# A change to a kernel

A Trainium2 kernel in Tile. Each change is traced through the code before it is run; then its result is given, and at the end why.

## The inputs

From the reference program:

~~~python
D_MODEL = 1024
BATCH = 1
SEQ = 128
DEPTH = 1
DEC_BATCH = 1
DEC_SEQ = 512
PAST_LEN = 128
GRID_W = 64
NA_HEADS = 8
HEAD_DIM = 64
NA_WIDTH = NA_HEADS * HEAD_DIM
WIN_R = 8
WIN_C = 16
ROPE_BASE = 10000.0
DN_HEADS = 8
DN_DK = 64
DN_DV = 64
DN_QK_WIDTH = DN_HEADS * DN_DK
DN_V_WIDTH = DN_HEADS * DN_DV
DN_CONV_CH = 2 * DN_QK_WIDTH + DN_V_WIDTH
CONV_W = 5
CHUNK = 64
D_FF = 4 * D_MODEL
N_MOD = 6
EPS = 1e-6
NEG_INF = -1e30
IN_SIZES = (NA_WIDTH, NA_WIDTH, NA_WIDTH, DN_CONV_CH, 2 * DN_HEADS, 2 * DN_HEADS, DN_V_WIDTH, D_MODEL, D_MODEL)
IN_COLS = 3 * NA_WIDTH + DN_CONV_CH + 4 * DN_HEADS + DN_V_WIDTH + 2 * D_MODEL
kernel_name = 'neighbourhood_deltanet_flow_step'
_drawn_inputs = setup_inputs
def setup_inputs(seed: int = 0) -> dict:
    key = jax.random.key(seed)
    ks = jax.random.split(key, 24)
    f32 = jnp.float32
    def nrm(k, shape, s):
        return jax.random.normal(k, shape, f32) * s
    dt = jnp.exp(jax.random.uniform(ks[16], (DEPTH, 2, DN_HEADS), f32, math.log(1e-3), math.log(1e-1)))
    return {
        'x_prompt': nrm(ks[0], (BATCH, SEQ, D_MODEL), 1.0),
        'x_sample': nrm(ks[1], (DEC_BATCH, DEC_SEQ, D_MODEL), 1.0),
        'c': nrm(ks[2], (DEC_BATCH, D_MODEL), 1.0),
        'cache_na_k': nrm(ks[3], (DEC_BATCH, DEPTH, NA_HEADS, PAST_LEN, HEAD_DIM), 1.0),
        'cache_na_v': nrm(ks[4], (DEC_BATCH, DEPTH, NA_HEADS, PAST_LEN, HEAD_DIM), 1.0),
        'state_delta': nrm(ks[5], (DEC_BATCH, DEPTH, 2, DN_HEADS, DN_DK, DN_DV), DN_DK ** -0.5),
        'c_ctx': nrm(ks[6], (D_MODEL,), 1.0),
        'w_ada': nrm(ks[7], (DEPTH, D_MODEL, N_MOD * D_MODEL), 0.5 * D_MODEL ** -0.5),
        'b_ada': nrm(ks[8], (DEPTH, N_MOD * D_MODEL), 0.02),
        'norm_pre1': 1.0 + nrm(ks[9], (DEPTH, D_MODEL), 0.05),
        'norm_post1': 1.0 + nrm(ks[10], (DEPTH, D_MODEL), 0.05),
        'norm_pre2': 1.0 + nrm(ks[11], (DEPTH, D_MODEL), 0.05),
        'norm_post2': 1.0 + nrm(ks[12], (DEPTH, D_MODEL), 0.05),
        'w_in': nrm(ks[13], (DEPTH, D_MODEL, IN_COLS), D_MODEL ** -0.5),
        'conv_w': nrm(ks[14], (DEPTH, CONV_W, DN_CONV_CH), CONV_W ** -0.5),
        'a_log': jnp.log(jax.random.uniform(ks[15], (DEPTH, 2, DN_HEADS), f32, 1.0, 16.0)),
        'dt_bias': dt + jnp.log(-jnp.expm1(-dt)),
        'dn_norm': 1.0 + nrm(ks[17], (DEPTH, DN_DV), 0.05),
        'na_rpb': nrm(ks[18], (DEPTH, NA_HEADS, 2 * WIN_R - 1, 2 * WIN_C - 1), 0.02),
        'w_ao': nrm(ks[19], (DEPTH, NA_WIDTH, D_MODEL), NA_WIDTH ** -0.5),
        'w_do': nrm(ks[20], (DEPTH, DN_V_WIDTH, D_MODEL), DN_V_WIDTH ** -0.5),
        'w_out': nrm(ks[21], (DEPTH, D_MODEL, D_MODEL), D_MODEL ** -0.5),
        'w_ff1': nrm(ks[22], (DEPTH, D_MODEL, D_FF), D_MODEL ** -0.5),
        'w_ff2': nrm(ks[23], (DEPTH, D_FF, D_MODEL), D_FF ** -0.5),
    }
def setup_inputs(seed=0):
    import zlib
    import numpy as np
    out = dict(_drawn_inputs(seed))
    spreads = {}
    factors = {'norm_post1': 3.523,
     'norm_pre2': 3.638,
     'norm_post2': 4.072,
     'dn_norm': 3.936,
     'na_rpb': 200.0,
     'cache_na_k': 2.699}
    for name, (base, spread) in spreads.items():
        noise = np.random.default_rng([zlib.crc32(name.encode()), seed]).standard_normal(out[name].shape)
        drawn = base * np.exp(spread * noise) if base else spread * noise
        out[name] = __import__('jax').numpy.asarray(drawn.astype(out[name].dtype))
    for name, factor in factors.items():
        out[name] = (out[name] * factor).astype(out[name].dtype)
    return out
~~~

## The kernel

This version passes the check below. Parts that the changes do not touch are left out, as marked.

~~~python
from contextlib import ExitStack
import numpy as np
import concourse.bass as bass
import concourse.tile as tile
from concourse import mybir
from concourse._compat import with_exitstack
F32 = mybir.dt.float32
F32R = mybir.dt.float32r
BF16 = mybir.dt.bfloat16
I32 = mybir.dt.int32
AF = mybir.ActivationFunctionType
ALU = mybir.AluOpType
AX = mybir.AxisListType
PSUM = bass.MemoryType.PSUM
P = 128
D = 1024
KT = 8
T = 640
HP = 4
EPS = 1e-6
# ... lines 21 to 27 stand in the diff
    p = np.arange(128)
    loc = p % 64
    same = (p[:, None] // 64) == (p[None, :] // 64)
    f64 = np.arange(64)
# ... lines 32 to 56 left out
    for i, parts in enumerate(packs):
        off = 0
        out = []
        for n, a in parts:
            a = np.asarray(a, np.float32)
            _CW[n] = (i, off, a.shape[1])
            off += a.shape[1]
            out.append(a)
        res.append(np.ascontiguousarray(np.concatenate(out, 1)))
# ... lines 66 to 82 left out
def body(ctx: ExitStack, tc: tile.TileContext, I, O, dbg=None):
    nc = tc.nc
    dbg = dbg or {}
    V, S, G, PE = nc.vector, nc.scalar, nc.gpsimd, nc.tensor
# ... lines 87 to 89 left out
    cpool = ctx.enter_context(tc.tile_pool(name="cpool", bufs=1))
    wpool = ctx.enter_context(tc.tile_pool(name="wpool", bufs=4))
    pp = ctx.enter_context(tc.tile_pool(name="pp", bufs=2, space=PSUM))
    def ps_mm():
        return pp.tile([P, 512], F32, tag="mm", name="ps_mm", bufs=2)
# ... lines 95 to 105 left out
    nc.scalar.dma_start(cst[0], I["consts0"])
# ... lines 107 to 114 left out
        V.tensor_scalar(i, x.bitcast(I32), 1, None, op0=ALU.logical_shift_right)
# ... lines 116 to 128 left out
        raw = pool[0].tile([P, 1024], F32, tag=tag, name="raw", bufs=pool[1])
# ... lines 130 to 132 left out
    def split(raw, kt, n, pool=None, eng=V):
        pool = pool or wpool
        hi = pool.tile([P, 1024], F32R, tag="whi", name="whi")
        lo = pool.tile([P, 1024], F32R, tag="wlo", name="wlo")
        S.copy(hi, raw)
        eng.tensor_tensor(lo, raw, hi.bitcast(F32), op=ALU.subtract)
        return [x.rearrange("p (k n) -> p k n", k=kt) for x in (hi, lo)]
    def load_w(src, kt, n, pool=None, eng=V):
        return split(load_raw(src), kt, n, pool, eng)
# ... lines 142 to 148 left out
    def mm3(out, pairs):
        n = len(pairs)
        for i, (ah, al, bh, bl) in enumerate(pairs):
# ... lines 152 to 157 left out
    mod1 = cpool.tile([P, 2, 8, 2], F32, tag="mod1", name="mod1")
    mod2 = cpool.tile([P, 2, 8, 2], F32, tag="mod2", name="mod2")
    g_d = tc.dram_tile([2, 2, D], F32, name="g_d")
    with tc.tile_pool(name="small0", bufs=1) as sp0:
        c2 = sp0.tile([P, 16], F32, tag="c2", name="c2")
        nc.scalar.dma_start(c2, I["c2"])
        nc.scalar.dma_start(b_ada, I["b_ada_c"])
        nc.scalar.dma_start(npre, I["norm_pre_c"])
        th0 = sp0.tile([P, 16], F32, tag="th0", name="th0")
        S.activation(th0, c2, AF.Tanh, scale=0.5)
        V.memset(csl, 0.0)
        V.scalar_tensor_tensor(th0, th0, 1.0, c2, op0=ALU.add, op1=ALU.mult)
        V.tensor_scalar(csl[:, :, 0:2], th0.rearrange("p (k r) -> p k r", r=2), 0.5, None, op0=ALU.mult)
    def ada_rows(c, pool):
        raws = [load_raw(I["w_ada"][c, :, i * 1024 : i * 1024 + 1024], tag=t).rearrange("p (k n) -> p k n", k=4)
                for i, t in enumerate(("whi", "wlo") if pool is gp else ("raw", "raw"))]
        ps = ps_mm()
        for k in range(KT):
            g = k % 4
            PE.matmul(ps[32 * g : 32 * g + 32, :256], csl[:, k, :], raws[k // 4][:, g, :],
                      start=(k < 4), stop=(k >= 4), tile_position=(0, 32 * g))
# ... lines 179 to 186 stand in the diff
        V.tensor_scalar(dst[:, 0, kk], pc[:, 0:2], b_ada[:, bcol + kk : bcol + kk + 1], None, op0=ALU.add)
# ... lines 188 to 195 stand in the diff
        for i, x in enumerate((gb, gn)):
            nc.sync.dma_start(x, I["gate_c"][which, j, i])
        V.tensor_tensor(gb, gb, pc[:2, :256], op=ALU.add)
        V.tensor_tensor(gb, gb, gn, op=ALU.mult)
        nc.sync.dma_start(g_d[which, :, j * 256 : j * 256 + 256], gb)
    def gate_bcast(which, pool):
        gB = pool.tile([P, 2, D], F32, tag="gB", name="gB", bufs=1)
        for r in range(2):
            nc.scalar.dma_start(gB[:, r], g_d[which, r : r + 1, :].to_broadcast([P, D]))
# ... lines 205 to 210 left out
    gp = gctx.enter_context(tc.tile_pool(name="gp", bufs=3, side="right", reuse_waits="tile"))
    rctx = ExitStack()
    tk = rctx.enter_context(tc.tile_pool(name="tk", bufs=1))
    ba = tk.tile([P, 5, 32], F32, tag="ba", name="ba")
    kqS = tk.tile([P, 2, HP, 644], F32, tag="kqS", name="kqS")
    kt = tk.tile([P, 5, 512], F32, tag="kt", name="kt")
    vt = tk.tile([P, 5, 512], F32, tag="vt", name="vt")
# ... lines 218 to 222 left out
    EgS = tk.tile([P, 10, 2, 4], F32, tag="EgS", name="EgS")
    SX = tk.tile([P, 10, 6, 8], F32, tag="SX", name="SX")
    rq2 = tk.tile([P, 10, 8], F32, tag="rq2", name="rq2")
    z_d = tc.dram_tile([P, 5, 512], F32, name="z_d")
    qk_d = tc.dram_tile([HP, 2, P, T], F32, name="qk_d")
# ... lines 228 to 235 left out
    with tc.tile_pool(name="xp", bufs=1, side="right") as xp:
        xh = [kqS.rearrange("p i a c -> p (i a c)")[:, i * 2560 : i * 2560 + 2560].rearrange("p (t c) -> p t c", t=5)
              for i in range(2)]
        xTs = [y.rearrange("p t c -> p (t c)").rearrange("p (k c) -> p k c", k=4) for y in (vt, kt)]
        xT = [y[:, k] for y in xTs for k in range(4)]
        rawp[:] = [xp, 6]
        with tc.manual_schedule(engines={mybir.EngineType.SP}):
            for t in range(5):
                for i in range(2):
                    nc.sync.dma_start(xh[i][:, t], I["x"][t, :, i * 512 : i * 512 + 512])
            ss = xp.tile([P, 5, 2], F32, tag="ss", name="ss")
            for a, b in ((0, 2), (2, 4), (4, 5)):
                for t in range(a, b):
                    for i in range(2):
                        sq = xp.tile([P, 512], F32, tag="xsq", name="xsq", bufs=2)
                        S.activation(sq, xh[i][:, t], AF.Square, accum_out=ss[:, t, i : i + 1])
                ms = xp.tile([P, 2], F32, tag="ms", name="ms", bufs=2)[:, : b - a]
                V.tensor_tensor(ms, ss[:, a:b, 0], ss[:, a:b, 1], op=ALU.add)
                V.tensor_scalar(ms, ms, 1.0 / D, EPS, op0=ALU.mult, op1=ALU.add)
                rr = newton_rsqrt(xp, ms, b - a, f"rr{a}")
# ... lines 256 to 264 left out
            AHEAD = 2
            for kk in range(KT + AHEAD):
                if kk in (1, 5):
# ... lines 268 to 274 stand in the diff
                if k % 2 == 0:
                    zh, zl = split(zw[k // 2], 2, 512, eng=G)
                hf = xp.tile([P, T], F32, tag="sq", name="hf", bufs=3)
                for r, sl in ((0, slice(0, 128)), (1, slice(128, 640))):
                    S.activation(hhi[:, k, sl], xT[k][:, sl], AF.Identity,
                                 scale=mod1[:, 1, k, r : r + 1], bias=mod1[:, 0, k, r : r + 1])
                    V.tensor_scalar(hf[:, sl], xT[k][:, sl], mod1[:, 1, k, r : r + 1], mod1[:, 0, k, r : r + 1],
# ... lines 282 to 289 left out
            nc.sync.dma_start(cst[1], I["consts1"])
            nc.sync.dma_start(dnw, I["dn_norm_b"])
            nc.sync.dma_start(ab[:, 0:32], I["a_dt"])
            nc.sync.dma_start(cw, I["conv_c"])
# ... lines 294 to 303 left out
    behind.append(lastd[0])
    for t in range(5):
# ... lines 306 to 308 left out
        S.activation(zt, ps, AF.Tanh, scale=0.5)
        V.scalar_tensor_tensor(zz, zt, 1.0, ps, op0=ALU.add, op1=ALU.mult)
        G.tensor_tensor(zz, zz, dnw, op=ALU.mult)
        nc.scalar.dma_start(z_d[:, t], zz)
    wba = cv.tile([P, KT, 32], F32, tag="wba", name="wba")
    with tc.issue_after(lastd[0]):
        nc.sync.dma_start(wba, I["w_ba"])
    baT = cv.tile([P, T], F32, tag="baT", name="baT")
    for half in range(2):
        a, w = HALVES[half]
        ps = ps_mm()
        for k2 in range(2):
            for i, y in enumerate((hhi, hlo)):
# ... lines 322 to 337 left out
    V.tensor_scalar(t1, t1, 1.0, None, op0=ALU.add)
# ... lines 339 to 341 left out
    S.activation(t2, t2, AF.Exp, scale=-1.0)
    V.tensor_scalar(t3, t2, 2.0, None, op0=ALU.add)
    V.reciprocal(t3, t3)
    V.tensor_tensor(t2, t2, t3, op=ALU.mult)
    V.tensor_tensor(t3, t2, t2, op=ALU.mult)
# ... lines 347 to 349 left out
        V.tensor_tensor(po, po, t3, op=ALU.mult)
        V.tensor_scalar(po, po, 2.0 / n, None, op0=ALU.add)
    V.tensor_tensor(po, po, t2, op=ALU.mult)
    V.scalar_tensor_tensor(po, t1, 0.0, po, op0=ALU.max, op1=ALU.add)
# ... lines 354 to 356 left out
    V.tensor_tensor(glo, gg, ghi.bitcast(F32), op=ALU.subtract)
# ... lines 358 to 373 left out
    for hq in range(2):
        hs = slice(64 * hq, 64 * hq + 64)
# ... lines 376 to 392 left out
    o, _ = _CW["h0"][1:]
    halves2 = cst[1][:, o + 127 : o + 129]
    for x in range(3):
# ... lines 396 to 431 left out
        if x < 2:
# ... lines 433 to 435 left out
            if x == 0:
                for y in (SF, SB):
                    G.tensor_copy(y[:, :, 5], rs)
                continue
            bb = bp.rearrange("p t (e h) -> p e t h", e=2)
            for d in range(2):
                G.tensor_tensor(bb[:, d], beta[:, :, 8 * d : 8 * d + 8], rs, op=ALU.mult)
            G.tensor_copy(SB[:, :, 4], bb[:, 1])
            for d in range(2):
                G.tensor_tensor(bb[:, d], bb[:, d], rs, op=ALU.mult)
            G.tensor_tensor(SF[:, :, 4], s4.rearrange("p (t h) -> p t h", t=5), rs, op=ALU.mult)
            G.tensor_copy(SF[:, :, 0], bb[:, 0])
            G.tensor_tensor(SF[:, :, 1], bb[:, 0], E4[:, 1], op=ALU.mult)
            G.tensor_tensor(SB[:, :, 2], bb[:, 1], E4[:, 2], op=ALU.mult)
            for par in range(2):
                sl = slice(64 * par, 64 * par + 64)
                G.tensor_copy(SX[sl, par : par + 9 : 2], SF[sl])
                G.tensor_copy(SX[sl, 1 - par], SB[sl, 0])
                G.tensor_copy(SX[sl, 3 - par : 10 - par : 2][:, ::-1], SB[sl, 1:5])
            V.scalar_tensor_tensor(rq2, SX[:, :, 5], 4.0 / 64, SX[:, :, 5], op0=ALU.mult, op1=ALU.mult)
    cbx.close()
    cvx.close()
    dump("vt", vt)
    od_d = tc.dram_tile([HP, P, T], F32, name="od_d")
    o_d = tc.dram_tile([5, P, 512], F32, name="o_d")
    gt_d = tc.dram_tile([16, P, T], F32, name="gt_d")
    dctx = ExitStack()
    dpx = ExitStack()
    dp = dpx.enter_context(tc.tile_pool(name="dp", bufs=1, side="right", reuse_waits="tile"))
    dn = dctx.enter_context(tc.tile_pool(name="dn", bufs=1, reuse_waits="tile"))
    rawp[:] = [gp, 2]
    idb = dn.tile([P, 128], BF16, tag="idb", name="idb")
    V.tensor_copy(idb, ident)
    negb = dn.tile([P, 2, 64], BF16, tag="negb", name="negb")
    V.tensor_copy(negb[:, 0], C("neg_up"))
    V.tensor_copy(negb[:, 1], C("neg_lo"))
    YZb = [[dn.tile([P, 512], F32, tag=f"YZ{d}{i}", name=f"YZ{d}{i}") for i in range(2)] for d in range(2)]
# ... lines 473 to 475 left out
    def bch(ap):
        return ap.unsqueeze(2).to_broadcast([P, 8, 64])
    def bcm(name):
        return C(name).unsqueeze(1).to_broadcast([P, 8, 64])
    def h8(ap):
        return ap.rearrange("p (h d) -> p h d", h=8)
    def tmp(name):
        return dp.tile([P, 512], F32, tag="tmp", name=name, bufs=2)
    def transpose4(src, out, ps=None):
        ps = ps_tp() if ps is None else ps
        for hp in range(HP):
            PE.transpose(ps[:, hp * 128 : hp * 128 + 128], src[:, hp * 128 : hp * 128 + 128], ident)
        S.copy(out.rearrange("p a b -> p (a b)"), ps)
    def decay(m, d, mv, stat, lower):
        ps = ps_tb() if (m, d) == (0, 1) else ps_tp()
        for i, g in enumerate((ghi, glo)):
            W = dp.tile([P, 512], F32R, tag="W", name="W", bufs=2)
            G.tensor_tensor(h8(W), bcm(mv), bch(g.bitcast(F32)[:, m, d * 8 : d * 8 + 8]), op=ALU.mult)
            PE.matmul(ps, MR[stat], W, start=(i == 0), stop=False)
        PE.matmul(h8(ps), idb, negb[:, lower].unsqueeze(1).to_broadcast([P, 8, 64]), start=False, stop=True)
# ... lines 496 to 500 left out
    HS = [slice(0, 64), slice(64, 128)]
    def grams(m):
        res = [ps_tp().rearrange("p (i a d) -> p i a d", i=2, a=4) for hq in range(2)]
        for hp in range(HP):
            for par in range(2):
                a = TS[m] + 64 * par
                for hq, hs in enumerate(HS):
                    PE.matmul(res[hq][HS[par], :, hp], kqS[hs, 0, hp, a : a + 64], kqS[hs, :, hp, a : a + 64], start=True, stop=True)
        return res
    QD = [slice(32 * i, 32 * i + 32) for i in range(4)]
# ... lines 511 to 517 stand in the diff
            known = m in seen
            if not known:
                seen.add(m)
            Dm = decay(m, d, "mv_le" if d == 0 else "mv_lt", "m_gt" if d == 0 else "m_ge", 0)
# ... lines 522 to 527 stand in the diff
                if known:
                    nc.scalar.dma_start(gst.rearrange("p q i a d -> p (q i a d)"), gr_d[m - 1])
                    gr = [gst[:, hq] for hq in range(2)]
                else:
                    gr = grams(m)
                    if mf != mb:
                        for hq in range(2):
                            S.copy(gst[:, hq], gr[hq])
                        nc.scalar.dma_start(gr_d[m - 1], gst.rearrange("p q i a d -> p (q i a d)"))
            for hq in range(2):
                V.tensor_tensor(hq_view(U[:, d])[:, hq], gr[hq][:, 0], hq_view(DB)[:, hq], op=ALU.mult)
            kq = dn.tile([P, 512], F32, tag="KQD", name=f"KQD{d}", bufs=4)
# ... lines 540 to 545 stand in the diff
        for b in range(1, 4):
            V.scalar_tensor_tensor(Ud, U5[:, b], C("blk")[:, b : b + 1], Ud, op0=ALU.mult, op1=ALU.add)
        V.tensor_tensor(Ud, Ud, C("s16").unsqueeze(1).to_broadcast([P, 16, 16]), op=ALU.mult)
        Y = dp.tile([P, 16, 16], F32, tag="Yd", name="Yd")
        V.tensor_copy(Y, C("i16").unsqueeze(2).to_broadcast([P, 16, 16]))
        for q in range(15, 0, -1):
            w = 16 - q
            tq = dp.tile([P, 16, 16], F32, tag="tq", name="tq")
            V.stream_shuffle(tq[:, q:, :].rearrange("p c u -> p (c u)"), Y[:, q:, :].rearrange("p c u -> p (c u)"),
# ... lines 555 to 567 stand in the diff
            for qd in range(4):
                c0 = h * 64 + 32 * (qd % 2)
                PE.matmul(pg_[QD[qd], u * 32 : u * 32 + 32], U[32 * qd : 32 * qd + 16, d, c0 : c0 + 32],
# ... lines 571 to 584 stand in the diff
            for par in range(2):
                r1, r2 = QD[2 * par], QD[2 * par + 1]
                PE.matmul(pg2[r2, u * 32 : u * 32 + 32], U[r1, d, h * 64 + 32 : h * 64 + 64], Zp[r1, u], start=True, stop=True,
                          tile_position=(64 * par, 64 * par + 32))
        Gm = dp.tile([P, 16, 32], F32, tag="Gm", name="Gm")
# ... lines 590 to 595 stand in the diff
                r1, r2 = QD[2 * par], QD[2 * par + 1]
                PE.matmul(pc2[r1, h * 32 : h * 32 + 32], Gm[r2, h], Yp[r2, h], start=True, stop=True,
                          tile_position=(64 * par + 32, 64 * par))
                PE.matmul(pc2[r2, h * 32 : h * 32 + 32], Yp[r2, 8 + h], Gm[r2, 8 + h], start=True, stop=True,
                          tile_position=(64 * par + 32, 64 * par + 32))
        YZ = [YZb[d][buf] for d in range(2)]
        for qd in range(4):
            c0 = 32 * (qd % 2)
            V.tensor_copy(h8(YZ[0])[QD[qd], :, c0 : c0 + 32], Yp[QD[qd], 0:8])
            S.copy(h8(YZ[1])[QD[qd], :, c0 : c0 + 32], Zp[QD[qd], 8:16])
        for par in range(2):
# ... lines 607 to 626 stand in the diff
                for hp in range(HP):
                    for d in range(2):
                        a = TS[m[d]] + ts[d].start
                        for hq, hs in enumerate(HS):
                            PE.matmul(ps[hq][ts[d], i, hp], kqS[hs, i, hp, a : a + 64], St[hs, d, hp], start=True, stop=True)
            kS = dn.tile([P, 512], F32, tag="kS", name="kS", bufs=1)
# ... lines 633 to 680 stand in the diff
        else:
            S.copy(ot, o1)
        if first:
# ... lines 684 to 693 stand in the diff
        V.tensor_tensor(s8, s8, rq2, op=ALU.mult)
        V.tensor_scalar(s8, s8, EPS, None, op0=ALU.add)
        rs = newton_rsqrt(dn, s8, 8, "fo")
        V.tensor_tensor(rs, rs, rq, op=ALU.mult)
        zt = dn.tile([P, 512], F32, tag="fzt", name="fzt")
        for sl, mm in hv:
# ... lines 700 to 705 stand in the diff
            a = TILES[mm][0]
            nc.scalar.dma_start(od_d[:, :, a + sl.start : a + sl.stop].rearrange("a p t -> p a t"), oT[:, :, sl])
    def fill_v(c):
        w = load_tok(I["w_v"][c], 256)
        cs = slice(c * 256, c * 256 + 256)
        for t in range(5):
            ps = ps_mm()
            mm3(ps[:, :256], tok_pairs(t, w))
            vv = gp.tile([P, 320], F32, tag="gth", name="vv")
            S.copy(vv[:, :256], ps[:, :256])
# ... lines 716 to 721 stand in the diff
        for half in range(2):
            ps = ps_mm()
            mm3(ps[:, :320], feat_pairs(whi, wlo, half))
            vv = gp.tile([P, 320], F32, tag="gth", name="qk")
            S.activation(vv, ps[:, :320], AF.Copy, scale=(-0.125 if mi == 0 else 1.0))
# ... lines 727 to 732 stand in the diff
            th = gp.tile([P, 320], F32, tag="gth", name="gth")
            ps = ps_mm()
# ... lines 735 to 783 stand in the diff
    rctx.close()
    lctx = ExitStack()
    mctx = ExitStack()
    mb = mctx.enter_context(tc.tile_pool(name="mb", bufs=1, reuse_waits="tile"))
    brh = [None, mb.tile([P, HP, T], F32R, tag="aoh", name="aoh")][::-1]
    brl = [None, mb.tile([P, HP, T], F32R, tag="aol", name="aol")][::-1]
    dop = mb.tile([P, KT, T], F32, tag="dop", name="dop")
# ... lines 791 to 793 left out
    with (
        tc.tile_pool(name="at0", bufs=2, side="right", reuse_waits="tile") as at0,
        tc.tile_pool(name="at", bufs=2, side="right", reuse_waits="tile") as at,
    ):
# ... lines 798 to 807 left out
        nc.scalar.dma_start(rope, I["rope"])
        ckT = at0.tile([P, HP, 128], F32, tag="ckT", name="ckT", bufs=1)
        nc.scalar.dma_start(ckT, I["ckT"])
        cvt = at0.tile([P, 512], F32, tag="cvt", name="cvt", bufs=1)
        nc.scalar.dma_start(cvt, I["cv"])
# ... lines 813 to 817 left out
        swap = [16 + i for i in range(16)] + list(range(16))
        bi, bth = [0, 1], [None, None]
        for hp in range(HP):
# ... lines 821 to 823 left out
            for mi in range(2):
# ... lines 825 to 829 left out
                if mi == 0:
                    qb = at0.tile([P, T], F32, tag="qb", name="qb")
                    S.copy(qb[:, 0:128], x[:, 0:128])
                    G.tensor_tensor(x[:, 128:640], x[:, 128:640], rope[:, 0:512], op=ALU.mult)
# ... lines 834 to 836 left out
                else:
                    G.tensor_tensor(x[:, 128:640], x[:, 128:640], rope[:, 0:512], op=ALU.mult)
# ... lines 839 to 841 left out
            for b in range(5):
# ... lines 843 to 845 left out
                sps = [ps_tp() for _ in range(2)]
                if b < 4:
                    for hs, ps in zip(hh, sps):
                        kg = kT[hs, 128:640].rearrange("p (r c) -> p r c", r=8)
                        lq = qb[hs, 128 + 128 * b : 256 + 128 * b]
                        PE.matmul(ps[:, 0:256].rearrange("p (r c) -> p r c", r=8), lq, kg[:, :, W0[b] : W0[b] + 32], start=True, stop=True)
                    for hs, ps in zip(hh, sps):
                        PE.matmul(ps[:, 256:384], qb[hs, 128 + 128 * b : 256 + 128 * b], ckT[hs, hp, :], start=True, stop=True)
                else:
                    for hs, ps in zip(hh, sps):
                        PE.matmul(ps[:, :128], qb[hs, 0:128], kT[hs, 0:128], start=True, stop=True)
                pTs = []
                for hq, ps in enumerate(sps):
                    h = 2 * hp + hq
                    st = at.tile([P, 8], F32, tag="st", name="st", bufs=4)
                    pr = at.tile([P, 384], F32, tag="pr", name="pr", bufs=3)
                    if b < 4:
                        if b != 2:
                            bt = bias[bi[hq]]
                            bi[hq] = (bi[hq] + 2) % 4
                            nc.scalar.dma_start(bt[:, 0:256], I["bias"][h, (0, 1, 1, 2)[b]])
                            G.tensor_scalar(bt[:, 0:256], bt[:, 0:256], -1.0, None, op0=ALU.mult)
                            bth[hq] = bt
                        s = at.tile([P, 384], F32, tag="s", name="s")
                        V.tensor_tensor_reduce(s, ps[:, 0:384], bth[hq], 1.0, 3.0e38, ALU.add, ALU.min, st[:, 0:1])
                    else:
                        V.tensor_reduce(st[:, 0:1], ps[:, :128], axis=AX.X, op=ALU.min)
                        s = ps[:, :128]
                    S.activation(pr[:, :nk], s, AF.Exp, bias=st[:, 0:1], scale=-1.0, accum_out=st[:, 1:2])
                    V.reciprocal(st[:, 2:3], st[:, 1:2])
                    V.tensor_scalar(pr[:, :nk], pr[:, :nk], st[:, 2:3], None, op0=ALU.mult)
                    pt = ps_st(hq)
                    for j in range(nj):
                        PE.transpose(pt[:, j * 128 : j * 128 + 128], pr[:, j * 128 : j * 128 + 128], ident)
                    pT = at.tile([P, 384], F32, tag="pT", name="pT", bufs=3)
                    S.copy(pT[:, :nk], pt[:, :nk])
                    pTs.append(pT)
                po_ = ps_st(2) if b % 2 else ps_tb()
                for j in range(nj):
                    for hq, (hs, pT) in enumerate(zip(hh, pTs)):
                        h = 2 * hp + hq
# ... lines 887 to 892 left out
                        PE.matmul(po_[hs, :128], vv, pT[:, j * 128 : j * 128 + 128], start=(j == 0), stop=(j == nj - 1))
                if b < 4:
                    oh, ol, ov = oh_g[:, b], ol_g[:, b], po_[:, :128].rearrange("p (r c) -> p r c", r=8)
                else:
# ... lines 897 to 903 stand in the diff
    octx = ExitStack()
    wo = []
    def load_wo(n, pool):
        for _ in range(n):
            i = len(wo) // 4
            hi, lo = load_w(I["w_out"][i // 2, :, i % 2 * 1024 : i % 2 * 1024 + 1024], 4, 256, pool)
            wo.extend((hi[:, j], lo[:, j]) for j in range(4))
    if True:
        brh[1] = mc.tile([P, HP, T], F32R, tag="doh", name="doh")
        brl[1] = mc.tile([P, HP, T], F32R, tag="dol", name="dol")
        for hp in range(HP):
# ... lines 915 to 918 left out
        for i in (1, 0):
            if i == 0:
                mcx.close()
                gctx.close()
# ... lines 923 to 928 left out
            for c in range(4):
                whi, wlo = load_w(I["w_br"][i, c], HP, 256)
                if i == 0 and c == 3:
                    load_wo(3, woA)
                for mi in range(2):
# ... lines 934 to 936 left out
                    for t0, t1 in TG:
                        sl = slice(t0 * 128, t1 * 128)
                        w = (t1 - t0) * 128
                        ps = ps_mm()
                        mm3(ps[:, :w], [(whi[:, k, mi * 128 : mi * 128 + 128], wlo[:, k, mi * 128 : mi * 128 + 128],
                                         brh[i][:, k, sl], brl[i][:, k, sl]) for k in range(HP)])
                        ga, da = g[:, sl], dop[:, j, sl]
                        V.scalar_tensor_tensor(da if i else ga, ga, 1.0, ps[:, :w], op0=ALU.add, op1=ALU.mult)
                        if i == 0:
                            mh, ml = mhi[:, t0:t1, j], mlo[:, t0:t1, j]
                            G.tensor_tensor(da, da, ga, op=ALU.add)
                            S.copy(mh, by_tile(da))
                            V.tensor_tensor(ml, by_tile(da), mh.bitcast(F32), op=ALU.subtract)
    mctx.close()
    hctx.close()
# ... lines 952 to 954 left out
    with (
        octx,
        tc.tile_pool(name="woB", bufs=5, side="right", reuse_waits="tile") as woB,
        tc.tile_pool(name="my", bufs=2, reuse_waits="tile") as my,
    ):
        gB1 = gate_bcast(0, my)
        load_wo(5, woB)
        for t in range(5):
            r = 0 if t == 0 else 1
            x1 = my.tile([P, D], F32, tag="x1", name="x1")
            nc.scalar.dma_start(x1, I["x"][t])
# ... lines 966 to 978 left out
            for i in range(2):
                sl = slice(i * 512, i * 512 + 512)
# ... lines 981 to 1036 left out
    def ff1(g):
# ... lines 1038 to 1043 left out
        def prod(raw, B, ps, first=True):
# ... lines 1045 to 1059 left out
        def done(out, op=ALU.min):
# ... lines 1061 to 1077 left out
        G.tensor_tensor(S2, A12, S2, op=ALU.add)
# ... lines 1079 to 1098 left out
        res = {"pr": fprompt(c, [fa.tile([P, 4, 128], F32R, tag="pr" + n, name="pr" + n, bufs=2) for n in "hl"])}
# ... lines 1100 to 1133 left out
        def prod(name, w, ps, dst, first=True, new=False):
# ... lines 1135 to 1156 left out
        G.tensor_tensor(T2, B21, T2, op=ALU.add)
# ... lines 1158 to 1160 left out
        prompt(1, split(B12, 2, 512, eng=G), b22)
# ... lines 1162 to 1195 left out
    with tc.tile_pool(name="fin", bufs=2, side="right", reuse_waits="tile") as fin_:
        gB2 = gate_bcast(1, fin_)
        w = {(kh, nh): split(w2_raw(7, kh, nh), 2, 512) for nh in range(2) for kh in range(2)}
        for blk in (None, (0, 0), (1, 0), (0, 1), (1, 1)):
            r = 0 if blk is None else 1
            if blk is None:
                parts = [(slice(0, 128), 0, slice(0, 128))]
                y = [R[4][:, n] for n in range(2)]
                lhs = [[x[:, k] for x in fpr] for k in range(4)]
            else:
                th, pair = blk
                parts = [(slice(64 * j, 64 * j + 64), 1 + 2 * pair + j, slice(64 * th, 64 * th + 64)) for j in range(2)]
# ... lines 1208 to 1228 left out
            for i in range(2):
                sl = slice(i * 512, i * 512 + 512)
# ... lines 1231 to 1235 left out
def _layout(i):
# ... lines 1237 to 1272 left out
    st = i["state_delta"][0, 0]
# ... lines 1274 to 1293 left out
def kernel(**inputs):
# ... lines 1295 to 1298 left out
    arrays, I, O = {}, {}, {}
    for n, v in a.items():
        arrays[f"in_{n}_dram"] = v
        I[n] = nc.dram_tensor(f"in_{n}_dram", v.shape, mybir.dt.from_np(v.dtype), kind="ExternalInput").ap()
    for n, s in _OUT.items():
        O[n] = nc.dram_tensor(f"out_{n}_dram", s, F32, kind="ExternalOutput").ap()
# ... lines 1305 to 1310 left out
    st = np.asarray(r["out_st_dram"]).reshape(2, 64, 8, 64).transpose(0, 2, 1, 3).reshape(1, 1, 2, 8, 64, 64)
# ... lines 1312 to 1318 left out
~~~

## The check

Each version is built for the chip and then run in the instruction-level simulator with its race detector on. The run must end, and the outputs must be finite and agree with the reference within bounds. A version can fail by a data race, a semaphore race, a deadlock, NaN or inf, wrong values, a read of memory that it has not written, or a refusal by the build. The simulator fills memory that was never written with NaN and refuses most reads of bytes that still belong to an earlier tile. Tile gives a tile its slot at its first write; tiles of one tag take their slots in the order in which the code first writes them, while other ready work may be reordered; a deadlock over slots is found when the kernel is built.

## Change 1, to the kernel above

~~~diff
--- before.py
+++ after.py
@@ -21,7 +21,7 @@
 NEG = -1e30
 TILES = [(0, 128), (128, 128), (256, 128), (384, 128), (512, 128)]
 HALVES = [(0, 320), (320, 320)]
-FILL = "qvmvmqmaqmmqggmmgqaq.gamgagq...aag.gggggg.q.g...aga...g..."
+FILL = ("qv", "vqmqmqmqmqmqmqmgmgagagagagagagaggagggggg")
 PAIRS = [(0, 0), (1, 4), (2, 3), (3, 2), (4, 1)]
 _CW = {}
 def _const_arrays():
@@ -179,8 +179,7 @@
         rows = pool.tile([P, 256], F32, tag="gth", name="adarow", bufs=3)
         S.copy(rows, ps[:, :256])
         return rows
-    def ada_cols(c, kk, dst, bcol, nsel, pool):
-        rows = ada_rows(c, pool)
+    def ada_cols(rows, kk, dst, bcol, nsel, pool):
         pc = ps_mm()
         for i in range(2):
             PE.matmul(pc[:, 2 * i : 2 * i + 2], rows[:, i * 128 : i * 128 + 128], C("sel"), start=True, stop=True)
@@ -188,8 +187,7 @@
         t = pool.tile([P, 2], F32, tag="adat", name="adat", bufs=2)
         V.tensor_scalar(t, pc[:, 2:4], b_ada[:, bcol + 8 + kk : bcol + 9 + kk], 1.0, op0=ALU.add, op1=ALU.add)
         V.tensor_scalar(dst[:, 1, kk], t, npre[:, nsel * 8 + kk : nsel * 8 + kk + 1], None, op0=ALU.mult)
-    def ada_gate(which, j, pool):
-        rows = ada_rows(16 + 4 * which + j, pool)
+    def ada_gate(rows, which, j, pool):
         pc = ps_mm()
         PE.matmul(pc[:2, :256], C("sel"), rows, start=True, stop=True)
         gb, gn = [pool.tile([2, 256], F32, tag="gth", name="gbn", bufs=3) for i in range(2)]
@@ -268,7 +266,7 @@
                     for i in range(2):
                         zw[kk // 4 * 2 + i] = load_raw(I["w_z"][kk // 4 * 2 + i], pool=(cv, 4))
                 if kk < KT:
-                    ada_cols(kk, kk, mod1, 0, 0, xp)
+                    ada_cols(ada_rows(kk, xp), kk, mod1, 0, 0, xp)
                 k = kk - AHEAD
                 if k < 0:
                     continue
@@ -511,7 +509,7 @@
     seen = set()
     gr_d = tc.dram_tile([4, P, 1024], F32, name="gr_d")
     def prep(mf, mb, buf):
-        U = dp.tile([P, 2, 512], F32, tag="U", name="U", bufs=1)
+        U = dp.tile([P, 2, 512], F32, tag="U", name="U", bufs=2)
         KQD = []
         gr = None
         for d, m in ((0, mf), (1, mb)):
@@ -522,6 +520,7 @@
             DB = tmp("DB")
             G.tensor_tensor(h8(DB), h8(Dm), bch(bp[:, m, d * 8 : d * 8 + 8]), op=ALU.mult)
             if d == 1:
+                yield
                 Dm = decay(m, 1, "mv_ge", "m_lt", 1)
             if gr is None or mf != mb:
                 gst = dp.tile([P, 2, 2, 4, 64], F32, tag="gst", name="gst")
@@ -540,6 +539,8 @@
             for hq in range(2):
                 V.tensor_tensor(hq_view(kq)[:, hq], gr[hq][:, 1], hq_view(Dm)[:, hq], op=ALU.mult)
             KQD.append(kq)
+            if d == 0:
+                yield
         U5 = U.rearrange("p d (h b c) -> p b (d h) c", h=8, b=4)
         Ud = dp.tile([P, 16, 16], F32, tag="Ud", name="Ud")
         V.tensor_scalar(Ud, U5[:, 0], C("blk")[:, 0:1], None, op0=ALU.mult)
@@ -555,13 +556,14 @@
                              [q] * 16 + [16 + q] * 16)
             V.tensor_tensor(tq[:, q:, :], tq[:, q:, :], Ud[:, :, q].unsqueeze(1).to_broadcast([P, w, 16]), op=ALU.mult)
             V.tensor_tensor(Y[:, q:, :], Y[:, q:, :], tq[:, q:, :], op=ALU.subtract)
-        Yp = dp.tile([P, 16, 32], F32, tag="Yp", name="Yp")
+        Yp = dp.tile([P, 16, 32], F32, tag="Yp", name="Yp", bufs=2)
         Yx = Y.rearrange("p c u -> p u c")
         for b in range(2):
             V.tensor_scalar(Yp[:, :, 16 * b : 16 * b + 16], Yx, C("blk2")[:, b : b + 1], None, op0=ALU.mult)
-        Zp = dp.tile([P, 16, 32], F32, tag="Zp", name="Zp")
+        Zp = dp.tile([P, 16, 32], F32, tag="Zp", name="Zp", bufs=2)
         flat = lambda t: t.rearrange("p u c -> p (u c)")
         V.transpose(flat(Zp), flat(Yp))
+        yield
         pg_ = ps_tb()
         for u in range(16):
             d, h = u // 8, u % 8
@@ -571,14 +573,16 @@
                           Zp[32 * qd : 32 * qd + 16, u], start=True, stop=True, tile_position=(32 * qd, 32 * qd))
         Gm = dp.tile([P, 16, 32], F32, tag="Gm", name="Gm")
         S.copy(flat(Gm), pg_)
+        yield
         pc_ = ps_tb()
         for u in range(16):
             for qd in range(4):
                 PE.matmul(pc_[QD[qd], u * 32 : u * 32 + 32], Gm[QD[qd], u], Yp[QD[qd], u], start=True, stop=True,
                           tile_position=(32 * qd, 32 * qd))
         V.tensor_tensor(Yp[:, :, 16:32], Yp[:, :, 16:32], pc_.rearrange("p (u c) -> p u c", u=16)[:, :, 16:32], op=ALU.subtract)
-        Zp = dp.tile([P, 16, 32], F32, tag="Zp", name="Zp")
+        Zp = dp.tile([P, 16, 32], F32, tag="Zp", name="Zp", bufs=2)
         V.transpose(flat(Zp), flat(Yp))
+        yield
         pg2 = ps_tb()
         for u in range(16):
             d, h = u // 8, u % 8
@@ -590,6 +594,7 @@
         for par in range(2):
             r2 = QD[2 * par + 1]
             S.copy(flat(Gm)[r2], pg2[r2])
+        yield
         pc2 = ps_tb()
         for h in range(8):
             for par in range(2):
@@ -607,20 +612,23 @@
             r1, r2 = QD[2 * par], QD[2 * par + 1]
             S.activation(h8(YZ[0])[r1, :, 32:64], pc2[r1, :256].rearrange("p (h c) -> p h c", h=8), AF.Copy, scale=-1.0)
             S.activation(h8(YZ[1])[r2, :, 0:32], pc2[r2, :256].rearrange("p (h c) -> p h c", h=8), AF.Copy, scale=-1.0)
-        return dict(YZ=YZ, KQD=KQD, m=(mf, mb))
+        prs.append(dict(YZ=YZ, KQD=KQD, m=(mf, mb)))
     def halves(si, m):
         a = si % 2
         return [(slice(64 * a, 64 * a + 64), m[0]), (slice(64 - 64 * a, 128 - 64 * a), m[1])]
-    def step(si, pr, St, first, last=False):
+    def rhs(si, m):
+        r = dn.tile([P, 512], F32, tag="r", name="r", bufs=2)
+        for d, (sl, mm) in enumerate(halves(si, m)):
+            G.tensor_tensor(h8(r)[sl], h8(vt[:, mm])[sl], bch(SX[:, si, 4])[sl], op=ALU.mult)
+        return r
+    def step(si, pr, r, st, first, last=False):
         m = pr["m"]
+        St = st[0]
         hv = halves(si, m)
         ts = [h[0] for h in hv]
         fx = [SX[:, si, i] for i in range(6)]
         def bhq(f, hq):
             return f[:, hq::2].unsqueeze(2).to_broadcast([P, 4, 64])
-        r = dn.tile([P, 512], F32, tag="r", name="r", bufs=1)
-        for d in range(2):
-            G.tensor_tensor(h8(r)[ts[d]], h8(vt[:, m[d]])[ts[d]], bch(fx[4])[ts[d]], op=ALU.mult)
         if St is not None:
             ps = [ps_st(2 * hq).rearrange("p (i a d) -> p i a d", i=2, a=4) for hq in range(2)]
             for i in range(2):
@@ -633,48 +641,52 @@
             for hq in range(2):
                 V.tensor_tensor(hq_view(kS)[:, hq], ps[hq][:, 0], bhq(fx[2], hq), op=ALU.mult)
             V.tensor_tensor(r, r, kS, op=ALU.subtract)
+            yield
         pv = ps_st(1)
         for h in range(8):
             hc = slice(h * 64, h * 64 + 64)
             for d in range(2):
                 PE.matmul(pv[ts[d], hc], pr["YZ"][d][ts[d], hc], r[ts[d], hc], start=True, stop=True)
+        if not last:
+            vd = dn.tile([P, 512], F32, tag="vd", name="vd", bufs=1)
+            V.tensor_tensor(h8(vd), h8(pv), bch(fx[1]), op=ALU.mult)
+        vn = dn.tile([P, 512], F32, tag="vn", name="vn", bufs=1)
+        V.tensor_tensor(h8(vn), h8(pv), bch(fx[0]), op=ALU.mult)
         if St is not None:
             qS = dn.tile([P, 512], F32, tag="qS", name="qS", bufs=1)
             for hq in range(2):
                 V.tensor_tensor(hq_view(qS)[:, hq], ps[hq][:, 1], bhq(fx[3], hq), op=ALU.mult)
         if not last:
-            vd = dn.tile([P, 512], F32, tag="vd", name="vd", bufs=1)
-            V.tensor_tensor(h8(vd), h8(pv), bch(fx[1]), op=ALU.mult)
-        vn = dn.tile([P, 512], F32, tag="vn", name="vn", bufs=1)
-        V.tensor_tensor(h8(vn), h8(pv), bch(fx[0]), op=ALU.mult)
-        Sn = None
+            Sn = dn.tile([P, 2, HP, 64], F32, tag="S", name="S", bufs=2)
+            if St is not None:
+                G.tensor_tensor(Sn.rearrange("p e a d -> p (e a) d"), St.rearrange("p e a d -> p (e a) d"),
+                                bch(EgS[:, si].rearrange("p e a -> p (e a)")), op=ALU.mult)
+        ot = dn.tile([P, 512], F32, tag="ot", name="ot", bufs=2)
+        if not first:
+            for sl, mm in hv:
+                nc.scalar.dma_start(ot[sl], o_d[mm, sl])
+            if St is not None:
+                G.tensor_tensor(ot, ot, qS, op=ALU.add)
+        yield
         if not last:
-            Sn = dn.tile([P, 2, HP, 64], F32, tag="S", name="S", bufs=2)
             pS = [ps_st(2 * d)[:, :256].rearrange("p (a d) -> p a d", a=4) for d in range(2)]
             for hp in range(HP):
                 for hq, hs in enumerate(HS):
                     hc = slice(128 * hp + 64 * hq, 128 * hp + 64 * hq + 64)
                     for d in range(2):
                         PE.matmul(pS[d][hs, hp], kt[ts[d], m[d], hc], vd[ts[d], hc], start=True, stop=True)
-            if St is not None:
-                G.tensor_tensor(Sn.rearrange("p e a d -> p (e a) d"), St.rearrange("p e a d -> p (e a) d"),
-                                bch(EgS[:, si].rearrange("p e a -> p (e a)")), op=ALU.mult)
             for d in range(2):
                 if St is not None:
                     V.tensor_tensor(Sn[:, d], Sn[:, d], pS[d], op=ALU.add)
                 else:
                     S.copy(Sn[:, d], pS[d])
+            st[0] = Sn
         o1 = ps_st(1)
         for h in range(8):
             hc = slice(h * 64, h * 64 + 64)
             for d in range(2):
                 PE.matmul(o1[ts[d], hc], pr["KQD"][d][ts[d], hc], vn[ts[d], hc], start=True, stop=True)
-        ot = dn.tile([P, 512], F32, tag="ot", name="ot", bufs=2)
         if not first:
-            for sl, mm in hv:
-                nc.scalar.dma_start(ot[sl], o_d[mm, sl])
-            if St is not None:
-                G.tensor_tensor(ot, ot, qS, op=ALU.add)
             V.tensor_tensor(ot, ot, o1, op=ALU.add)
         elif St is not None:
             V.tensor_tensor(ot, qS, o1, op=ALU.add)
@@ -684,10 +696,9 @@
             for sl, mm in hv:
                 nc.scalar.dma_start(o_d[mm, sl], ot[sl])
         else:
-            fin.append(lambda: finish_o(ot, hv, fx[5], rq2[:, si]))
-        return Sn
+            fin.append(finish_o(ot, hv, fx[5], rq2[:, si]))
     def finish_o(ot, hv, rq, rq2):
-        fz = dn.tile([P, 512], F32, tag="vd", name="fz")
+        fz = dn.tile([P, 512], F32, tag="fz", name="fz")
         S.activation(fz, ot, AF.Square)
         s8 = dn.tile([P, 8], F32, tag="fs8", name="fs8", bufs=2)
         V.tensor_reduce(s8, h8(fz), axis=AX.X, op=ALU.add)
@@ -700,6 +711,9 @@
             nc.scalar.dma_start(zt[sl], z_d[sl, mm])
         G.tensor_tensor(h8(zt), h8(zt), bch(rs), op=ALU.mult)
         V.tensor_tensor(ot, ot, zt, op=ALU.mult)
+        yield
+        yield
+        yield
         oT = dn.tile([P, HP, 128], F32, tag="fzt", name="oT")
         transpose4(ot, oT)
         for sl, mm in hv:
@@ -716,6 +730,7 @@
             nc.sync.dma_start(v_d[t, :, cs], vv[:, :256])
             if t == 0:
                 nc.sync.dma_start(O["vc"][:, cs], vv[:, :256])
+            yield
     def fill_qk(i):
         hp, mi = i // 2, i % 2
         whi, wlo = load_w(I["w_qk"][i], KT, 128)
@@ -727,6 +742,7 @@
             nc.sync.dma_start(qk_d[hp, mi, :, half * 320 : half * 320 + 320], vv)
             if mi == 1 and half == 0:
                 nc.sync.dma_start(O["kc"][hp], vv[:, 0:128])
+            yield
     def fill_gate(j):
         whi, wlo = load_w(I["w_gate"][j], KT, 128)
         for half in range(2):
@@ -735,49 +751,88 @@
             mm3(ps[:, :320], feat_pairs(whi, wlo, half))
             S.activation(th, ps[:, :320], AF.Tanh, scale=0.5)
             nc.sync.dma_start(gt_d[j, :, half * 320 : half * 320 + 320], th)
+            yield
     def fill_mod(i):
-        ada_cols(8 + i, i, mod2, 24, 1, gp)
+        rows = ada_rows(8 + i, gp)
+        yield lambda: ada_cols(rows, i, mod2, 24, 1, gp)
     def fill_ada(i):
-        ada_gate(i // 4, i % 4, gp)
-    cnt = dict.fromkeys("vqgma", 0)
-    fns = dict(v=fill_v, q=fill_qk, g=fill_gate, m=fill_mod, a=fill_ada)
-    segs = FILL.split(".")
-    def fill():
-        for ch in segs.pop(0) if segs else "":
-            fns[ch](cnt[ch])
+        rows = ada_rows(16 + i, gp)
+        yield lambda: ada_gate(rows, i // 4, i % 4, gp)
+    def dense(kinds):
+        cnt = cnts
+        fns = dict(v=fill_v, q=fill_qk, g=fill_gate, m=fill_mod, a=fill_ada)
+        late = None
+        for ch in kinds:
+            i = cnt[ch]
             cnt[ch] += 1
-    def ahead(f, offset, *args):
+            for new in fns[ch](i):
+                if late:
+                    late()
+                late = new
+                yield
+        if late:
+            late()
+    cnts = dict.fromkeys("vqgma", 0)
+    prs, fin = [], []
+    def ahead(offset, *gens):
         with tc.high_priority(offset=offset):
-            return f(*args)
-    fin = []
-    fill()
-    prs = ahead(prep, 3000, *PAIRS[0], 0)
-    St = None
-    for n in range(5):
-        nxt = ahead(prep, 3000, *PAIRS[n + 1], (n + 1) % 2) if n < 4 else None
-        if n == 3:
-            dpx.close()
-        fill()
-        for a in range(2):
-            done, fin[:] = list(fin), []
-            St = ahead(step, 3000, 2 * n + a, prs, St, (a == 0) if n == 0 else n <= 2, n == 4 and a == 1)
-            for f in done:
-                ahead(f, 3000)
-            fill()
-        if n == 0:
-            so, si_ = [x.rearrange("(e k) (a q v) -> q k e a v", e=2, q=2, v=64) for x in (O["st"], I["state"])]
-            for d in range(2):
-                for hq, hs in enumerate(HS):
-                    nc.scalar.dma_start(so[hq, :, d], St[hs, d])
-            St = dn.tile([P, 2, HP, 64], F32, tag="S", name="S0", bufs=2)
-            for d in range(2):
-                for hq, hs in enumerate(HS):
-                    nc.scalar.dma_start(St[hs, d], si_[hq, :, d])
-        prs = nxt
-    for f in fin:
-        ahead(f, 3000)
-    while len(segs) > 1:
-        fill()
+            for g in gens:
+                next(g, None)
+    for _ in dense(FILL[0]):
+        pass
+    with tc.manual_schedule(engines={mybir.EngineType.PE}):
+        units = dense(FILL[1])
+        fins = []
+        def slot(*parts):
+            for off, g in parts:
+                ahead(off, g)
+            fins.extend(fin)
+            fin.clear()
+            for f in fins:
+                ahead(3000, f)
+            ahead(4000, units)
+        preps = [prep(*PAIRS[n], n % 2) for n in range(5)]
+        for n in (0, 1):
+            for _ in range(3):
+                slot((3000, preps[n]))
+        for _ in range(4):
+            slot()
+        for _ in range(4):
+            slot((3000, preps[0]))
+        st = [None]
+        r = rhs(0, PAIRS[0])
+        for n in range(5):
+            P1, P2 = [preps[i] if i < 5 else iter(()) for i in (n + 1, n + 2)]
+            for a in range(2):
+                si = 2 * n + a
+                s_ = step(si, prs[n], r, st, (a == 0) if n == 0 else n <= 2, si == 9)
+                for i in range(0 if st[0] is not None else 1, 3):
+                    slot((5000, s_))
+                    if i == 1 and si < 9:
+                        with tc.high_priority(offset=4500):
+                            r = rhs(si + 1, PAIRS[(si + 1) // 2])
+                    if n == 4 and i == 2:
+                        slot()
+            if n == 0:
+                so, si_ = [x.rearrange("(e k) (a q v) -> q k e a v", e=2, q=2, v=64) for x in (O["st"], I["state"])]
+                for d in range(2):
+                    for hq, hs in enumerate(HS):
+                        nc.scalar.dma_start(so[hq, :, d], st[0][hs, d])
+                st[0] = dn.tile([P, 2, HP, 64], F32, tag="S", name="S0", bufs=2)
+                for d in range(2):
+                    for hq, hs in enumerate(HS):
+                        nc.scalar.dma_start(st[0][hs, d], si_[hq, :, d])
+            if n < 3:
+                slot((3000, P2))
+            if n < 4:
+                for i in range(4):
+                    slot((3000, P1), *([(3000, P2)] if i < 2 else []))
+            if n == 3:
+                dpx.close()
+        for _ in range(3):
+            slot()
+    for _ in units:
+        pass
     dump("od", od_d)
     behind.clear()
     dctx.close()
@@ -897,7 +952,6 @@
                     oh, ol, ov = brh[0][:, hp, 0:128], brl[0][:, hp, 0:128], po_[:, :128]
                 S.copy(oh, ov)
                 V.tensor_tensor(ol, ov, oh.bitcast(F32), op=ALU.subtract)
-    fill()
     TG = [(0, 3), (3, 5)]
     def by_tile(ap):
         return ap.rearrange("p (t c) -> p t c", c=128)
~~~

### Trace

1. The hunks, in order.
- `FILL` becomes two strings.
- `ada_cols`/`ada_gate` take `rows` (tag `gth`, 3 slots).
- The xp caller nests `ada_rows`.
- `U`, `Yp` and `Zp` go to 2 slots.
- `prep` gains six yields and appends to `prs`.
- `r` moves to `rhs`, 2 slots.
- `step` gains yields. `vd`/`vn`, the decay multiply into `Sn` and the `ot` load move.
- `fz` gets its own tag.
- `finish_o` gains three yields.
- The fills yield. `fill_mod`/`fill_ada` yield a closure.
- The driver becomes `slot(...)` under a manual PE order.
- The trailing `fill()` is gone.

2. Is all filler work still done? FILL[0] gives one q and one v. FILL[1] is v, then "qm" seven times, "gm", "ga" seven times, then "ggagggggg". Totals: v 2, q 8, m 8, a 8, g 1+7+8=16. That matches `gt_d` with 16 rows, the 8 q units of `qk_d`, 8 mod columns and 2x4 gates. `for _ in units: pass` drains the rest before `dctx.close()`, so the removed `fill()` leaves nothing unwritten. `cnts`, `prs` and `fin` are bound before the first `dense` runs.

3. Are the deferred closures called, each once? After m, `late` is the lambda; the next unit's first yield calls it and sets `late = new`. The final a is followed by g, so `ada_gate(rows, 1, 3)` runs. Each lambda holds its own generator's `rows` and `i`.

4. Can `gth` deadlock with three slots? Nearest case, a then g: rows0, th0, gb0, gn0, th1. With rows0 and th0 live, gb0 takes the third slot. gn0 needs one: th0 frees after its DMA, and rows0 frees after `PE.matmul(pc[:2, :256], C("sel"), rows...)`, which needs neither gb nor gn. That matmul stands after g's first mm3 in PE order, and neither waits for gn0. For m then q: rows, vv, then `ada_cols` allocates no `gth` tile. Slots come from a free pool, so a live rows tile does not block the others.

5. Does `ps_mm` (2 slots) hold out? The next unit's `ps` is drained by ScalarE before or alongside `pc`. Each `ps` reader needs at most a `gth` slot, whose release (step 4) stands on earlier PE work. At gn0 the wait is on the pc matmul, not on gn0's own consumer, so no cycle forms.

6. How many `next` calls does `prep` need? Yields: end of d=0; before the second decay of d=1; after the transpose; after Gm; after the second Zp; after the second Gm. That is seven segments. The driver gives preps[0] and [1] three each, then preps[0] four. In trip n, P1 gets four and P2 gets 1+2=3. For n=3, P1=preps[4] gets four and P2 is empty. So `prs[n]` exists before trip n, and `dpx.close()` at n=3 follows the last segment of preps[4].

7. What outlives a yield in `prep`?
- For pair (0,0), `gr` is PSUM from `ps_tp`, held to segment 3. Between, decay(0,1) uses `ps_tb`, units use `mm`, no finish exists yet, and prep 1 has not begun. Nothing asks for `ps_tp`.
- Other pairs recompute `gr`, or load it from `gr_d` where the tile is known, in the same segment as its use.
- `DB` of d=1 crosses a yield on `tmp` (2 slots). The interleaved P1 segment 5 makes no printed `tmp` tile. Where decay puts `Dm` is left out.

8. Slots of overlapping preps.
- `U`: last read in pg2 (segment 6). prep 2 writes its own at the P2 slot of n=0, when prep 0 is finished and prep 1 holds one: two.
- `Yp`: the same count.
- `Zp`: prep0 a, prep1 a, prep0 b. prep0 a's last readers are pg_'s matmuls in segment 4, before segment 5 writes b. In trip n=0: prep1 b at i=1, then prep2 a; prep0 b was freed in segment 7.
- `Gm`, single: P1 uses it in segments 4 to 7 while P2 is only in 2 or 3.
- `KQD`, four: prep 2's first comes after both n=0 steps, whose o1 matmuls release prep 0's pair.
- `YZb[..][n%2]`: prep 2 rewrites buffer 0 in trip 1, after the steps of trip 0.

9. `gr_d`: m=3 is added to `seen` in prep 2 segment 2 but stored in segment 3. Its reader is prep 3 segment 1, in trip 1; prep 2 segment 3 ran in trip 0. Store precedes load in code order and Tile tracks it. m=2 and m=4/1 follow likewise.

10. `step` segments. si=0: `st[0]` is None, one yield, `range(1,3)` gives two calls. Others: two yields, three calls. `St = st[0]` is read at the first call, after the former step set `st[0] = Sn`, or S0 after n=0. `S` has two slots: si0 A, si1 B, S0 A, si2 B once the output DMAs have read it. The G multiply into Sn comes before the yield, with St still live in the other slot. si=9 creates no Sn or vd and reads neither.

11. PSUM in `step`: ps_st(0)/(2) hold k and q products. qS reads index 1 before the second yield; pS takes the same tags after it. pv's readers vd and vn precede o1 on ps_st(1). Finish uses `ps_tp` only. No tag is retaken ahead of its reader's issue.

12. `r`: rhs(si+1) comes after i==1, where pv read the old r; two slots. Halves are 0:64 and 64:128 in either order, so all partitions are written. `PAIRS[(si+1)//2]` agrees with `prs` of that step.

13. `ot`/`o_d`: the load now precedes the yield. si=1 loads `o_d[0]`, stored in si=0's last segment. n=3 loads tiles 3 and 2, stored in n=2; n=4 loads 4 and 1, from n=1. At si=2..5 qS is read after the yield; the next qS comes one step later.

14. Finish needs four calls. si=6 finishes in slot S and ends in S+3, where si=7's begins after it (`fins` order). `fzt` is thus written zt6, oT6, zt7, oT7: one slot works. ot7 is first written at S+2 with ot6 live: two slots. For si=8 the extra slot puts its end at i=1 of si=9, after ot9 takes the second slot. si=9: own slot, extra slot, then two of the three trailing ones.

15. Legality: the moved G operations are SBUF only; V operations read one PSUM tensor each. Space: U adds 4096 B, Yp and Zp 2048 each, r and fz 2048 each, 12288 B in all per partition. Against the roughly 208 KiB usable that the Trainium skill's SBUF page gives for trn2, the total cannot be formed, as several pools are left out.

16. Weighing: no cycle, stale read or lost unit appears. Riskiest new access is `ada_gate` reading `rows` after a later unit has taken `gth` slots, closed by the matmul on `rows` needing neither gb nor gn. Residual risk is the unseen space total and the PE manual order with raised priorities. The forecast is a pass.

Verdict before the run: it passes the check (chance of passing: 77 in 100).

### Result

The version passed the check.

## Why change 1 passed

A near version deadlocked:

~~~text
DeadlockException: Deadlock detected!
Tile r_3205 (needed by I-3206, InstTensorTensor from kernel.py::622) is waiting for a slot of tag 'r' (without tag= or offset=, a tile's tag is its name) of pool 'dn' (bufs=2); all of that tag's slots are held by r_2942, r_3009.
Tile W_3432 (needed by I-3433, InstTensorTensor from kernel.py::491) is waiting for a slot of tag 'W' (without tag= or offset=, a tile's tag is its name) of pool 'dp' (bufs=2); all of that tag's slots are held by W_3311, W_3314.
[cut]
~~~

From that version to this one:

~~~diff
--- before.py
+++ after.py
@@ -22,5 +22,5 @@
 TILES = [(0, 128), (128, 128), (256, 128), (384, 128), (512, 128)]
 HALVES = [(0, 320), (320, 320)]
-FILL = ("qv", "vqmqmqmqmqmqmqmgmgagagagagagagaggaggggg")
+FILL = ("qv", "vqmqmqmqmqmqmqmgmgagagagagagagaggagggggg")
 PAIRS = [(0, 0), (1, 4), (2, 3), (3, 2), (4, 1)]
 _CW = {}
@@ -557,9 +557,9 @@
             V.tensor_tensor(tq[:, q:, :], tq[:, q:, :], Ud[:, :, q].unsqueeze(1).to_broadcast([P, w, 16]), op=ALU.mult)
             V.tensor_tensor(Y[:, q:, :], Y[:, q:, :], tq[:, q:, :], op=ALU.subtract)
-        Yp = dp.tile([P, 16, 32], F32, tag="Yp", name="Yp")
+        Yp = dp.tile([P, 16, 32], F32, tag="Yp", name="Yp", bufs=2)
         Yx = Y.rearrange("p c u -> p u c")
         for b in range(2):
             V.tensor_scalar(Yp[:, :, 16 * b : 16 * b + 16], Yx, C("blk2")[:, b : b + 1], None, op0=ALU.mult)
-        Zp = dp.tile([P, 16, 32], F32, tag="Zp", name="Zp")
+        Zp = dp.tile([P, 16, 32], F32, tag="Zp", name="Zp", bufs=2)
         flat = lambda t: t.rearrange("p u c -> p (u c)")
         V.transpose(flat(Zp), flat(Yp))
@@ -581,5 +581,5 @@
                           tile_position=(32 * qd, 32 * qd))
         V.tensor_tensor(Yp[:, :, 16:32], Yp[:, :, 16:32], pc_.rearrange("p (u c) -> p u c", u=16)[:, :, 16:32], op=ALU.subtract)
-        Zp = dp.tile([P, 16, 32], F32, tag="Zp", name="Zp")
+        Zp = dp.tile([P, 16, 32], F32, tag="Zp", name="Zp", bufs=2)
         V.transpose(flat(Zp), flat(Yp))
         yield
~~~

Most fragile are the small inverse tiles of two overlapping `prep` generators. `preps[0]` and `preps[1]` each run three segments before `preps[0]` runs its last four. First writes therefore come as Yp of prep 0, Zp a0, Yp of prep 1, Zp a1, then Zp b0 in segment 5 of prep 0. The near version had one slot for each tag.

There, Yp of prep 1 needs Yp of prep 0 released, and its last readers are in segment 7, behind b0. Zp b0 is first written after a1 in tag order, and a1 is the transpose of Yp of prep 1. That is a cycle from the printed lines alone.

`tag="Yp", name="Yp", bufs=2` and the two `tag="Zp", name="Zp", bufs=2` lines open it. Yp of prep 1 gets its own slot, and b0 takes the slot that a0 leaves after the `pg_` matmuls of segment 4. The other difference, one more `g` in `FILL[1]`, adds the sixteenth gate unit, which the near version left out; it comes at the end of the units and takes no part in this cycle.

The printed message names only `r` and `W`, each with two slots held. They are likely queued behind the blocked work; the cut part may name Yp or Zp. The deciding rule, slots at first write and in code order per tag, is in the stated check. Before the change `prep` ran whole, each inverse finished before the next, so one slot sufficed.

On a chip. No chip run of this version is shown, and a pass in the simulator leaves that open.

The trace in hindsight. Step 8 decided it: it put the Zp tiles in order "prep0 a, prep1 a, prep0 b", found the reader that frees a0 in segment 4, and gave Yp two slots by the same count. It did not show that one slot would close a cycle, and step 16 named `gth` as riskiest instead. Recounted: six yields and seven segments, two calls at si=0 and three at the others, 16 g units, 12288 B of growth.



Step 7 left the place of `Dm` open, step 15 the space total and step 16 the manual PE order; the pass settles the build and slot questions for this version. Steps 7 and 11 rested partly on the left-out `ps_tb`, `ps_tp` and `ps_st` definitions.

To carry over. When a routine that ran whole is cut into generators that overlap, write out per tag the first writes in code order and, for each, the reader that frees its slot. Look for a tile whose release needs a later tile of another tag queued behind the waiting routine.
